# A change to a kernel

A Trainium2 kernel in raw Bass. Each change is traced through the code before it is run; then its result is given, and at the end why.

## The inputs

From the reference program:

~~~python
D_MODEL = 1024
BATCH = 1
SEQ = 512
DEPTH = 2
CTX_LEN = 256
GRID_W = 64
MIX_W = D_MODEL
N_GROUPS = 4
GROUP_W = MIX_W // N_GROUPS
IN_W = 8 * GROUP_W
NA_HEADS = 4
NA_HEAD_DIM = GROUP_W // NA_HEADS
NA_ROWS = 8
NA_COLS = 16
CONV_K = 3
FOURIER_HEADS = 4
FOURIER_DIM = GROUP_W // FOURIER_HEADS
S5_CH = 16
S5_GROUPS = GROUP_W // S5_CH
S5_STATE = 64
PEER_HEADS = 8
PEER_KEYS = 128
PEER_EXPERTS = PEER_KEYS * PEER_KEYS
PEER_TOPK = 16
PEER_QDIM = 256
PEER_HALF = PEER_QDIM // 2
PEER_CHUNK = 128
N_MOD = 6
EPS = 1e-6
NEG = -1e30
kernel_name = "hybrid_natten_conv_fnet_s5_peer_dit"
_drawn_inputs = setup_inputs
def setup_inputs(seed: int = 0) -> dict:
    key = jax.random.key(seed)
    ks = iter(jax.random.split(key, 40))
    f32 = jnp.float32
    def nrm(shape, s):
        return jax.random.normal(next(ks), shape, f32) * s
    D = D_MODEL
    n_idx = jnp.arange(S5_STATE, dtype=f32)
    return {
        "x": nrm((BATCH, SEQ, D), 1.0),
        "c": nrm((BATCH, D), 1.0),
        "ctx": nrm((BATCH, CTX_LEN, D), 1.0),
        "c_ctx": nrm((D,), 1.0),
        "ada_w": nrm((DEPTH, D, N_MOD * D), 0.5 * D ** -0.5),
        "ada_b": nrm((DEPTH, N_MOD * D), 0.02),
        "norm1_g": 1.0 + nrm((DEPTH, D), 0.02),
        "norm2_g": 1.0 + nrm((DEPTH, D), 0.02),
        "w_in": nrm((DEPTH, D, IN_W), D ** -0.5),
        "na_rpb": nrm((DEPTH, NA_HEADS, 2 * NA_ROWS - 1, 2 * NA_COLS - 1), 0.02),
        "conv_w": nrm((DEPTH, CONV_K, GROUP_W), CONV_K ** -0.5),
        "s5_a_re": -0.5 + nrm((DEPTH, 2, S5_GROUPS, S5_STATE), 0.01),
        "s5_a_im": math.pi * n_idx + nrm((DEPTH, 2, S5_GROUPS, S5_STATE), 0.01),
        "s5_b_re": nrm((DEPTH, 2, S5_GROUPS, S5_STATE, S5_CH), (2.0 * S5_CH) ** -0.5),
        "s5_b_im": nrm((DEPTH, 2, S5_GROUPS, S5_STATE, S5_CH), (2.0 * S5_CH) ** -0.5),
        "s5_c_re": nrm((DEPTH, 2, S5_GROUPS, S5_CH, S5_STATE), (2.0 * S5_STATE) ** -0.5),
        "s5_c_im": nrm((DEPTH, 2, S5_GROUPS, S5_CH, S5_STATE), (2.0 * S5_STATE) ** -0.5),
        "s5_log_dt": jax.random.uniform(next(ks), (DEPTH, 2, S5_GROUPS), f32,
                                        minval=math.log(1e-3), maxval=math.log(1e-1)),
        "s5_d": nrm((DEPTH, GROUP_W), 1.0),
        "s5_w_glu": nrm((DEPTH, GROUP_W, GROUP_W), GROUP_W ** -0.5),
        "grp_g": 1.0 + nrm((DEPTH, N_GROUPS, GROUP_W), 0.02),
        "w_out": nrm((DEPTH, MIX_W, D), MIX_W ** -0.5),
        "peer_wq": nrm((DEPTH, D, PEER_HEADS * PEER_QDIM), D ** -0.5),
        "peer_keys": nrm((DEPTH, PEER_HEADS, 2, PEER_KEYS, PEER_HALF), PEER_HALF ** -0.5),
        "peer_u": nrm((DEPTH, PEER_EXPERTS, D), D ** -0.5),
        "peer_v": nrm((DEPTH, PEER_EXPERTS, D), 1.0),
        "final_g": 1.0 + nrm((D,), 0.02),
    }
def setup_inputs(seed=0):
    import zlib
    import numpy as np
    out = dict(_drawn_inputs(seed))
    spreads = {}
    factors = {}
    for name, (base, spread) in spreads.items():
        noise = np.random.default_rng([zlib.crc32(name.encode()), seed]).standard_normal(out[name].shape)
        drawn = base * np.exp(spread * noise) if base else spread * noise
        out[name] = __import__('jax').numpy.asarray(drawn.astype(out[name].dtype))
    for name, factor in factors.items():
        out[name] = (out[name] * factor).astype(out[name].dtype)
    return out
~~~

## The kernel

This version passes the check below. Parts that the changes do not touch are left out, as marked.

~~~python
import math
from contextlib import ExitStack
import numpy as np
import concourse.bass as bass
from concourse import mybir
F32 = mybir.dt.float32
U32 = mybir.dt.uint32
ALU = mybir.AluOpType
ACT = mybir.ActivationFunctionType
AX = mybir.AxisListType
P = 128
D = 1024
KC = D // P
SEQ, CTX = 512, 256
TOK = SEQ + CTX
NT, NTL = TOK // P, SEQ // P
# ... lines 17 to 19 left out
NH, DH = 4, 64
GRID_W, ROWS = 64, SEQ // 64
# ... lines 22 to 25 left out
PH, PK, TOPK = 8, 128, 16
HALVES = 2 * PH
# ... lines 28 to 32 left out
        self.sem, self.n = sem, 0
    def on(self, ins, by=1):
        ins.then_inc(self.sem, by)
        self.n += by
        return self.n
def done(eng, signal, ins):
    eng.wait_ge(signal.sem, signal.on(ins))
class Machine:
    def __init__(self, nc, ctx):
# ... lines 42 to 45 left out
        self.x = ctx.enter_context(nc.sbuf_tensor("x_stream", [P, NT, D], F32))
        self.ident = ctx.enter_context(nc.sbuf_tensor("ident", [P, P], F32))
# ... lines 48 to 50 left out
        self.gate2 = ctx.enter_context(nc.sbuf_tensor("gate2_rows", [P, 2, D], F32))
        self.h = ctx.enter_context(nc.sbuf_tensor("h_tok", [P, NT, D], F32))
# ... lines 53 to 55 left out
        self.big = ctx.enter_context(nc.sbuf_tensor("big", [P, HALVES * TOK], F32))
        self.bank = [ctx.enter_context(nc.psum_tensor(f"bank{i}", [P, 512], F32)) for i in range(8)]
    def part(self, first, pattern, **sizes):
# ... lines 59 to 61 left out
class Stage:
    def __init__(self, m, last=False):
        self.m, self.nc, self.stack, self.last = m, m.nc, ExitStack(), last
# ... lines 65 to 69 left out
    def sem(self, name):
        sem = self.stack.enter_context(self.nc.semaphore(name))
        self.m.spent.append(sem.num)
        return Signal(sem)
    def sb(self, name, shape, dtype=F32):
        return self.stack.enter_context(self.nc.sbuf_tensor(f"{name}_{self.m.stages}", shape, dtype))
    def block(self):
        return self.stack.enter_context(self.nc.Block(no_gpsimd_drain=not self.last))
def bcast(ap, shape):
    return ap.broadcast_to(shape)
# ... lines 80 to 85 left out
def stage_load(m, a):
    nc = m.nc
    with Stage(m) as s:
        loads, c_in, c_out = s.sem("loads_done"), s.sem("cond_loaded"), s.sem("silu_done")
# ... lines 90 to 92 left out
        def _(sp):
            c_in.on(sp.dma_start(raw[:, :, :], a["cond"]), 16)
            loads.on(sp.dma_start(m.x[:, :NTL, :], a["x"].rearrange("(t p) d -> p t d", p=P)), 16)
            loads.on(sp.dma_start(m.x[:, NTL:, :], a["ctx"].rearrange("(t p) d -> p t d", p=P)), 16)
            loads.on(sp.dma_start(m.ident[:, :], a["ident"]), 16)
            loads.on(sp.dma_start(m.pick[:, :, :], a["pick"]), 16)
            loads.on(sp.dma_start(m.iota[:, :], a["iota"]), 16)
            sp.wait_ge(loads.sem, loads.n)
# ... lines 101 to 104 left out
def stage_modulation(m, a, l, rows, ht):
    nc = m.nc
    NB = N_MOD * D // 512
    W = 3
    with Stage(m) as s:
        ring = m.part(0, "w k n", w=W, k=KC, n=512)
        mod = s.sb("mod", [2, N_MOD, D])
        bias = m.h[0:2, :, :]
# ... lines 113 to 118 left out
        biasv = bias[:, :, :].rearrange("a j d -> a (j d)")
# ... lines 120 to 122 left out
        def _(sp):
            for r in range(2):
                small.on(sp.dma_start(bias[r:r + 1, :, :].rearrange("a j d -> a (j d)"), a["ada_b"][l:l + 1, :]), 16)
# ... lines 126 to 135 left out
        def _(pe):
# ... lines 137 to 145 left out
            for st in range(2):
                for b in range(NB):
                    n = st * NB + b
                    if n >= 4:
                        pe.wait_ge(cp.sem, n - 3)
                    bc.on(nc.tensor.matmul(m.bank[4 + n % 4][:, :], m.pick[:, st, :], modv[:, 512 * b:512 * b + 512],
# ... lines 152 to 164 left out
        def _(act):
            for n in range(2 * NB):
                st, b = divmod(n, NB)
                act.wait_ge(bc.sem, n + 1)
                dst = rowv[:, st, 512 * b:512 * b + 512] if b < 10 else m.gate2[:, st, 512 * (b - 10):512 * (b - 9)]
                cp.on(nc.scalar.activation(dst, m.bank[4 + n % 4][:, :], ACT.Copy))
class Norm:
    def __init__(self, s, m, rows, sc, sh, ht, tiles, banks, junk=None):
        self.m, self.rows, self.sc, self.sh, self.ht, self.tiles, self.banks = m, rows, sc, sh, ht, tiles, banks
        self.junk, self.ssq = junk or s.sb("squares", [P, D]), s.sb("ssq", [P, NT])
        self.squared, self.mean, self.root, self.h_done, self.turned, self.copied, self.scaled = (
            s.sem(n) for n in ("squares_done", "mean_done", "root_done", "h_done", "h_transposed", "hT_copied", "h_scaled"))
    def scalar(self, act):
        m, n, ssq = self.m, len(self.tiles), self.ssq
        for t in self.tiles:
            done(act, self.squared, m.nc.scalar.activation(self.junk[:, :], m.x[:, t, :], ACT.Square,
                                                           accum_out=ssq[:, t:t + 1]))
        act.wait_ge(self.mean.sem, 2)
        self.root.on(m.nc.scalar.activation(ssq[:, :n], ssq[:, :n], ACT.Sqrt))
        for i, t in enumerate(self.tiles):
            for c in range(2):
                act.wait_ge(self.turned.sem, 2 * i + c + 1)
                bank = m.bank[self.banks[(2 * i + c) % len(self.banks)]]
                self.copied.on(m.nc.scalar.activation(self.ht[:, 4 * c:4 * c + 4, t * P:(t + 1) * P],
                                                      bank[:, :].rearrange("p (k n) -> p k n", k=4), ACT.Copy))
    def vector(self, dve):
        m, n, ssq, V = self.m, len(self.tiles), self.ssq, self.m.nc.vector
        dve.wait_ge(self.squared.sem, n)
        done(dve, self.mean, V.tensor_scalar(ssq[:, :n], ssq[:, :n], 1.0 / D, EPS, ALU.mult, ALU.add))
        self.mean.on(V.reciprocal(ssq[:, :n], ssq[:, :n]))
        dve.wait_ge(self.root.sem, 1)
        for t in self.tiles:
            st = t // NTL
            done(dve, self.scaled, V.scalar_tensor_tensor(out=m.h[:, t, :], in0=m.x[:, t, :], scalar=ssq[:, t:t + 1],
                                                          in1=self.rows[:, st, self.sc, :], op0=ALU.mult, op1=ALU.mult))
            self.h_done.on(V.tensor_tensor(m.h[:, t, :], m.h[:, t, :], self.rows[:, st, self.sh, :], ALU.add))
        dve.wait_ge(self.h_done.sem, n)
    def tensor(self, pe):
        m, banks = self.m, self.banks
        for i, t in enumerate(self.tiles):
            pe.wait_ge(self.h_done.sem, i + 1)
            for c in range(2):
                u = 2 * i + c
                if u >= len(banks):
                    pe.wait_ge(self.copied.sem, u - len(banks) + 1)
                for k in range(4):
                    last = m.nc.tensor.transpose(m.bank[banks[u % len(banks)]][:, k * P:(k + 1) * P],
                                                 m.h[:, t, (4 * c + k) * P:(4 * c + k + 1) * P], m.ident[:, :])
                self.turned.on(last)
        pe.wait_ge(self.copied.sem, 2 * len(self.tiles))
class Project:
    def __init__(self, s, m, w_view, groups, ht, places, banks):
        self.m, self.w, self.groups, self.ht, self.places, self.banks = m, w_view, groups, ht, places, banks
        self.loaded = [s.sem(f"w_loaded{j}") for j in range(len(places))]
        self.used, self.multiplied, self.copied = s.sem("w_used"), s.sem("product_done"), s.sem("product_copied")
        self.u_pe = self.u_act = 0
    def outs(self, g):
        _col, dst, feat, spans = self.groups[g]
        if feat:
            return [(dst[:, b, t0:t0 + n], b, t0, n) for b in range(2) for t0, n in spans]
        return [(dst[:, t, :], None, t * P, GW) for t in spans]
    def sync(self, sp):
        W = len(self.places)
        for g, (col, *_r) in enumerate(self.groups):
            if g >= W:
                sp.wait_ge(self.used.sem, g - W + 1)
            self.loaded[g % W].on(sp.dma_start(self.places[g % W], self.w[:, :, GW * col:GW * (col + 1)]), 16)
    def tensor_group(self, pe, g):
        nc, W, NB = self.m.nc, len(self.places), len(self.banks)
        w = self.places[g % W]
        pe.wait_ge(self.loaded[g % W].sem, 16 * (g // W + 1))
        for _dst, b, t0, n in self.outs(g):
            if self.u_pe >= NB:
                pe.wait_ge(self.copied.sem, self.u_pe - NB + 1)
            bank = self.m.bank[self.banks[self.u_pe % NB]]
            for k in range(KC):
                lhs, rhs = (self.ht[:, k, t0:t0 + P], w[:, k, :]) if b is None \
                    else (w[:, k, b * P:(b + 1) * P], self.ht[:, k, t0:t0 + n])
                last = nc.tensor.matmul(bank[:, :n], lhs, rhs, start=(k == 0), stop=(k == KC - 1))
            self.multiplied.on(last)
            self.u_pe += 1
        pe.wait_ge(self.multiplied.sem, self.u_pe)
        self.used.on(pe.nop())
    def scalar_group(self, act, g):
        for dst, _b, _t0, n in self.outs(g):
            act.wait_ge(self.multiplied.sem, self.u_act + 1)
            bank = self.m.bank[self.banks[self.u_act % len(self.banks)]]
            self.copied.on(self.m.nc.scalar.activation(dst, bank[:, :n], ACT.Copy))
            self.u_act += 1
def stage_inputs(m, a, l, rows, groups, w_view, ht, seeds, tmp, wide, lc, base):
    nc = m.nc
    with Stage(m) as s:
        norm = Norm(s, m, rows, SC1, SH1, ht, list(range(NT)), (0, 1, 2, 3))
        w = s.sb("w_ring", [P, 2, KC, GW])
        proj = Project(s, m, w_view, groups, ht, [w[:, j, :, :] for j in range(2)], (4, 5, 6, 7))
        s5 = S5Weights(s, m, a, l, seeds, tmp, wide, lc, base)
        block = s.block()
        @block.sync
        def _(sp):
            s5.sync(sp)
            proj.sync(sp)
        @block.scalar
        def _(act):
            norm.scalar(act)
            for g in range(len(groups)):
                proj.scalar_group(act, g)
        @block.vector
        def _(dve):
            norm.vector(dve)
            s5.vector(dve)
        @block.tensor
        def _(pe):
# ... lines 277 to 282 stand in the diff
    with Stage(m) as s:
        bias = s.sb("pos_bias", [P, NH, 16, GRID_W])
        falling = ht[:, 0:6, :].rearrange("p k t -> p (k t)")[:, 0:NH * 16 * GRID_W] \
# ... lines 286 to 303 stand in the diff
            loads.on(sp.dma_start(flip[:, :], a["flip"]), 16)
            for h in range(NH):
                for half in range(2):
                    src = bass.AP(tensor=a["rpb"].tensor,
                                  offset=((l * NH + h) * rows + 1 - half) * pad,
                                  ap=[[1, GRID_W], [pad, 16], [1, GRID_W]])
# ... lines 310 to 406 stand in the diff
    nc = m.nc
    with Stage(m) as s:
        z = s.sb("conv_z", [P, 2, TOK + 4])
        w = s.sb("conv_w", [P, 2, 3])
        loads, ch, fin = s.sem("conv_w_loaded"), s.sem("conv_chain"), s.sem("conv_done")
        tp, cp = s.sem("conv_transposed"), s.sem("conv_copied")
        spans = spans_of(tiles)
        block = s.block()
        @block.sync
        def _(sp):
            loads.on(sp.dma_start(w[:, :, :], a["conv_w"][l]), 16)
        @block.vector
        def _(dve):
            for n in range(2):
                ch.on(nc.vector.memset(z[:, n, :], 0.0))
            dve.wait_ge(ch.sem, ch.n)
            dve.wait_ge(loads.sem, 16)
            for f in range(2):
                for st, t0, n in spans:
                    z0 = t0 + 1 + 2 * st
                    t = slice(t0, t0 + n)
                    done(dve, ch, nc.vector.tensor_tensor(z[:, f, z0:z0 + n], cc[:, f, t], cx[:, f, t], ALU.mult))
                    done(dve, ch, nc.vector.tensor_scalar(cx[:, f, t], z[:, f, z0 - 1:z0 - 1 + n], w[:, f, 0:1], None, ALU.mult))
                    for j in (1, 2):
                        done(dve, ch, nc.vector.scalar_tensor_tensor(out=cx[:, f, t], in0=z[:, f, z0 - 1 + j:z0 - 1 + j + n],
                                                                     scalar=w[:, f, j:j + 1], in1=cx[:, f, t],
                                                                     op0=ALU.mult, op1=ALU.add))
                    fin.on(nc.vector.tensor_tensor(cx[:, f, t], cx[:, f, t], cb[:, f, t], ALU.mult))
        @block.tensor
        def _(pe):
            pe.wait_ge(fin.sem, 2 * len(spans))
            for i, t in enumerate(tiles):
                for f in range(2):
                    last = nc.tensor.transpose(m.bank[i][:, f * P:(f + 1) * P], cx[:, f, t * P:(t + 1) * P], m.ident[:, :])
                tp.on(last)
        @block.scalar
        def _(act):
            for i, t in enumerate(tiles):
                act.wait_ge(tp.sem, i + 1)
                cp.on(nc.scalar.activation(y[:, t, GW:2 * GW], m.bank[i][:, 0:GW], ACT.Copy))
def stage_fourier(m, a, fz, y, tiles):
    nc = m.nc
    with Stage(m) as s:
        tab = [s.sb("dft_lat", [P, NTL, 2, SEQ]), s.sb("dft_ctx", [P, NT - NTL, 2, CTX])]
        ch = s.sb("dft_channels", [P, 2, P])
        pf = s.sb("dft_positions", [P, 2, 2, TOK])
        loads, mm, cp, om, oc = (s.sem(n) for n in ("dft_loaded", "pos_mm", "pos_copied", "chan_mm", "four_copied"))
        spans = spans_of(tiles)
        block = s.block()
        first = [(st, t0, n, f, c) for st, t0, n in spans for f in range(2) for c in range(2)]
        @block.sync
        def _(sp):
            loads.on(sp.dma_start(ch[:, :, :], a["dft_chan"]), 16)
            loads.on(sp.dma_start(tab[0][:, :, :, :], a["dft_lat"]), 16)
            if len(spans) > 1:
                loads.on(sp.dma_start(tab[1][:, :, :, :], a["dft_ctx"]), 16)
        @block.tensor
        def _(pe):
            pe.wait_ge(loads.sem, loads.n)
            for i, (st, t0, n, f, c) in enumerate(first):
                if i >= 4:
                    pe.wait_ge(cp.sem, i - 3)
                for lt in range(n // P):
                    last = nc.tensor.matmul(m.bank[i % 4][:, :n], fz[:, t0 // P + lt, f * P:(f + 1) * P],
                                            tab[st][:, lt, c, :], start=(lt == 0), stop=(lt == n // P - 1))
                mm.on(last)
            pe.wait_ge(cp.sem, len(first))
            for i, t in enumerate(tiles):
                if i >= 4:
                    pe.wait_ge(oc.sem, i - 3)
                for f in range(2):
                    for c in range(2):
                        last = nc.tensor.matmul(m.bank[4 + i % 4][:, f * P:(f + 1) * P], pf[:, f, c, t * P:(t + 1) * P],
                                                ch[:, c, :], start=(c == 0), stop=(c == 1))
                om.on(last)
        @block.scalar
        def _(act):
            for i, (st, t0, n, f, c) in enumerate(first):
                act.wait_ge(mm.sem, i + 1)
                cp.on(nc.scalar.activation(pf[:, f, c, t0:t0 + n], m.bank[i % 4][:, :n], ACT.Copy))
            for i, t in enumerate(tiles):
                act.wait_ge(om.sem, i + 1)
                oc.on(nc.scalar.activation(y[:, t, 2 * GW:3 * GW], m.bank[4 + i % 4][:, 0:GW], ACT.Copy))
# ... lines 490 to 492 left out
class S5Weights:
    def __init__(self, s, m, a, l, seeds, tmp, wide, lc, base):
# ... lines 495 to 501 left out
        self.loads, self.chain, self.placed = s.sem("s5_loaded"), s.sem("s5_chain"), s.sem("s5_placed")
    def sync(self, sp):
        a, l = self.a, self.l
        self.loads.on(sp.dma_start(self.pr[:, :, :], a["s5_params"][l]), 16)
        self.loads.on(sp.dma_start(self.bw[:, :, :, :], a["s5_b"][l]), 16)
        self.loads.on(sp.dma_start(self.cw[:, :, :, :], a["s5_c"][l]), 16)
    def vector(self, dve):
        V = self.m.nc.vector
        ch, wd, loads, K = self.chain, self.placed, self.loads, 10
# ... lines 511 to 513 left out
        def tt(o, x, z, op):
            done(dve, ch, V.tensor_tensor(o, x, z, op))
        def ts(o, x, s1, op0, s2=None, op1=None):
            done(dve, ch, V.tensor_scalar(o, x, s1, s2, op0, op1) if op1 else V.tensor_scalar(o, x, s1, None, op0))
        def stt(o, x, c, z, op0, op1):
            done(dve, ch, V.scalar_tensor_tensor(out=o, in0=x, scalar=c, in1=z, op0=op0, op1=op1))
# ... lines 520 to 530 left out
        dve.wait_ge(loads.sem, loads.n)
# ... lines 532 to 537 left out
        done(dve, ch, V.reciprocal(dt, dt))
# ... lines 539 to 565 left out
        done(dve, ch, V.reciprocal(den, den))
# ... lines 567 to 574 left out
        wide_f = lambda f: bcast(f.unsqueeze(2), [P, UNITS, 16])
# ... lines 576 to 604 left out
        done(dve, ch, V.memset(base[:, 0, :, 0:1], 1.0))
        done(dve, ch, V.memset(base[:, 1, :, 0:1], 0.0))
        n, j = 1, 0
        while n < BASE:
            c0, s0 = base[:, 0, :, 0:n], base[:, 1, :, 0:n]
            E = [bcast(seeds[:, j, q, :].unsqueeze(2), [P, UNITS, n]) for q in range(2)]
# ... lines 611 to 616 left out
def stage_s5(m, a, l, u, y, tiles, seeds, radius, wide, lc, base, ht):
    nc = m.nc
    order = [d * 8 + 4 * f + j for f in range(2) for d in range(2) for j in range(4)]
    with Stage(m) as s:
        tab = ht[:, 0:4, :].rearrange("p (a c) t -> p a c t", a=2)
        bu = ht[:, 4:8, :].rearrange("p (a c) t -> p a c t", a=2)
        wr, g_, pr = (m.part(i, "q t", q=q, t=TOK) for i, q in ((0, 2), (2 * TOK, 2), (4 * TOK, 4)))
        yf = m.part(8 * TOK, "f t", f=2, t=TOK)
        gl, sg = (m.part(10 * TOK + i * 2 * GW, "f n", f=2, n=GW) for i in (0, 1))
# ... lines 626 to 628 left out
        loads, tp, lbc, tb, bm, be, ch, pd, ym, tch = (s.sem(n) for n in (
# ... lines 630 to 637 left out
        def _(sp):
            loads.on(sp.dma_start(dsk[:, :], a["s5_d"][l]), 16)
            loads.on(sp.dma_start(gl, a["s5_w_glu"][l].rearrange("(f p) n -> p f n", p=P)), 16)
        @block.gpsimd
        def _(pool):
            G = nc.gpsimd
            for i, un in enumerate(order):
# ... lines 645 to 648 left out
                done(pool, tch, G.tensor_copy(sn[:, 0:BASE], base[:, 1, un, :]))
                n, j = BASE, BASE.bit_length() - 1
                while n < TOK:
                    w = min(n, TOK - n)
                    E = [seeds[:, j, q, un:un + 1] for q in range(3)]
                    for out, a0, e0, a1, e1 in ((c, c, 0, sn, 2), (sn, c, 1, sn, 0)):
                        tch.on(G.tensor_scalar(tt_[:, 0, :w], a0[:, 0:w], E[e0], 1.0, ALU.mult, ALU.mult))
                        done(pool, tch, G.tensor_scalar(tt_[:, 1, :w], a1[:, 0:w], E[e1], 1.0, ALU.mult, ALU.mult))
                        last = G.tensor_tensor(out[:, n:n + w], tt_[:, 0, :w], tt_[:, 1, :w], ALU.add)
                        if n + w < TOK or out is c:
                            done(pool, tch, last)
# ... lines 660 to 662 left out
        def _(pe):
            for d in range(2):
                for f in range(2):
                    for c in range(2):
                        k = 4 * d + 2 * f + c
                        last = nc.tensor.transpose(m.bank[k // 4][:, (k % 4) * P:(k % 4 + 1) * P],
                                                   wide[:, d, f, c, :, :].rearrange("p j h -> p (j h)"), m.ident[:, :])
                tp.on(last)
            pe.wait_ge(lbc.sem, 2)
            def drives(i):
# ... lines 673 to 677 left out
                if d == 0:
                    cx_, lt = u[q, f, SEQ:TOK], u[q, f, 0:SEQ]
                else:
                    cx_ = bass.AP(tensor=u.tensor, offset=u[q, f, TOK - 1:TOK].offset, ap=[u[q, f, 0:1].ap[0], [-1, CTX]])
                    lt = bass.AP(tensor=u.tensor, offset=u[q, f, SEQ - 1:SEQ].offset, ap=[u[q, f, 0:1].ap[0], [-1, SEQ]])
                D_ = drive[i % 2]
                for c in range(2):
                    lhs = lb[q, 4 * d + 2 * f + c, :]
                    nc.tensor.matmul(D_[2][:, c * CTX:(c + 1) * CTX], lhs, cx_, start=True, stop=True)
                    last = nc.tensor.matmul(D_[c][:, :], lhs, lt, start=True, stop=True)
                bm.on(last)
            def readout(i):
# ... lines 690 to 692 left out
                lat, cx_ = ((CTX, 0), (0, SEQ))[d]
                if i == 8:
                    pe.wait_ge(sk.sem, 2)
                for q in range(4):
# ... lines 697 to 699 left out
                    nc.tensor.matmul(read_lat[o, :], lhs, pr[:, q, lat:lat + SEQ], start=first, stop=last_)
                    last = nc.tensor.matmul(read_ctx[o, 0:CTX], lhs, pr[:, q, cx_:cx_ + CTX], start=first, stop=last_)
# ... lines 702 to 708 left out
            pe.wait_ge(loads.sem, loads.n)
            for i, t in enumerate(tiles):
# ... lines 711 to 716 left out
                for f in range(2):
                    last = nc.tensor.transpose(m.bank[2 + i % 2][:, f * P:(f + 1) * P], pr[:, f, t * P:(t + 1) * P],
                                               m.ident[:, :])
                gt.on(last)
        @block.scalar
        def _(act):
            for k in range(2):
                act.wait_ge(tp.sem, k + 1)
                lbc.on(act.activation(lb[:, 4 * k:4 * k + 4, :], m.bank[k][:, :].rearrange("p (b n) -> p b n", b=4), ACT.Copy))
            for i in range(UNITS):
# ... lines 727 to 729 left out
                for c in range(2):
                    act.activation(bu[:, i % 2, c, 0:CTX], drive[i % 2][2][:, c * CTX:(c + 1) * CTX], ACT.Copy)
                    last = act.activation(bu[:, i % 2, c, CTX:TOK], drive[i % 2][c][:, :], ACT.Copy)
# ... lines 733 to 737 left out
            for i, t in enumerate(tiles):
# ... lines 739 to 743 left out
        def _(dve):
            V = nc.vector
            dve.wait_ge(loads.sem, loads.n)
            for i, un in enumerate(order):
# ... lines 748 to 756 left out
                done(dve, ch, V.tensor_tensor(g_[:, 1, :], b[:, 0, :], sn, ALU.mult))
                ch.on(V.tensor_tensor(wr[:, 0, :], wr[:, 0, :], g_[:, 0, :], ALU.add))
                done(dve, ch, V.tensor_tensor(wr[:, 1, :], wr[:, 1, :], g_[:, 1, :], ALU.subtract))
                r = bcast(radius[:, un:un + 1], [P, TOK])
# ... lines 761 to 766 left out
                out = [pr[:, q, :] if un < 8 else reversed_columns(pr, q, TOK) for q in range(4)]
# ... lines 768 to 771 left out
                if i in (7, 15):
                    f = i // 8
                    dve.wait_ge(ym.sem, i + 1)
                    sk.on(V.scalar_tensor_tensor(out=yf[:, f, 0:SEQ], in0=u[:, f, 0:SEQ], scalar=dsk[:, f:f + 1],
                                                 in1=read_lat[:, :], op0=ALU.mult, op1=ALU.add))
                    sk.on(V.scalar_tensor_tensor(out=yf[:, f, SEQ:TOK], in0=u[:, f, SEQ:TOK], scalar=dsk[:, f:f + 1],
                                                 in1=read_ctx[:, 0:CTX], op0=ALU.mult, op1=ALU.add))
            for i, t in enumerate(tiles):
# ... lines 780 to 782 left out
def stage_merge(m, a, l, rows, y, yt, tiles):
    nc = m.nc
    n = len(tiles)
    with Stage(m) as s:
        w = m.part(0, "k d", k=KC, d=D)
        gg = s.sb("group_gains", [P, D])
        junk, ssq = s.sb("g_squares", [P, GW]), s.sb("g_ssq", [P, NT, 4])
        prod = s.sb("gated", [P, D])
        w_in, g_in = s.sem("w_out_loaded"), s.sem("gains_loaded")
        sq, ms, rt, yn, tp, ev, mm, add = (s.sem(x) for x in ("g_squares_done", "g_mean", "g_root", "y_normed",
# ... lines 793 to 799 left out
        def _(act):
            for t in tiles:
                for g in range(4):
                    done(act, sq, nc.scalar.activation(junk[:, :], y[:, t, g * GW:(g + 1) * GW], ACT.Square,
                                                       accum_out=ssq[:, t, g:g + 1]))
            act.wait_ge(ms.sem, 2)
            rt.on(nc.scalar.activation(ssq[:, :n, :], ssq[:, :n, :], ACT.Sqrt))
            for i, t in enumerate(tiles):
                for c in range(2):
                    act.wait_ge(tp.sem, 2 * i + c + 1)
                    ev.on(nc.scalar.activation(yt[:, 4 * c:4 * c + 4, t * P:(t + 1) * P],
                                               m.bank[(2 * i + c) % 4][:, :].rearrange("p (k n) -> p k n", k=4),
                                               ACT.Copy))
        @block.vector
        def _(dve):
            V = nc.vector
            dve.wait_ge(sq.sem, 4 * n)
            done(dve, ms, V.tensor_scalar(ssq[:, :n, :], ssq[:, :n, :], 1.0 / GW, EPS, ALU.mult, ALU.add))
            ms.on(V.reciprocal(ssq[:, :n, :], ssq[:, :n, :]))
# ... lines 819 to 825 left out
            for i, t in enumerate(tiles):
                for c in range(2):
                    dve.wait_ge(mm.sem, 2 * i + c + 1)
                    cols = slice(512 * c, 512 * c + 512)
                    done(dve, add, V.tensor_tensor(prod[:, cols], m.bank[4 + (2 * i + c) % 4][:, :],
                                                   rows[:, t // NTL, G1, cols], ALU.mult))
                    add.on(V.tensor_tensor(m.x[:, t, cols], m.x[:, t, cols], prod[:, cols], ALU.add))
        @block.tensor
        def _(pe):
            for i, t in enumerate(tiles):
                pe.wait_ge(yn.sem, 4 * (i + 1))
                for c in range(2):
# ... lines 838 to 840 left out
                    for k in range(4):
                        last = nc.tensor.transpose(m.bank[u % 4][:, k * P:(k + 1) * P],
                                                   y[:, t, (4 * c + k) * P:(4 * c + k + 1) * P], m.ident[:, :])
                    tp.on(last)
            pe.wait_ge(w_in.sem, 16)
            for i, t in enumerate(tiles):
# ... lines 847 to 857 left out
def stage_peer(m, a, l, rows, ht, w_view, tiles):
    nc = m.nc
    uv = a[f"peer_uv{l}"]
    with Stage(m) as s:
        ring = m.ring[:, :].rearrange("p (r d) -> p r d", r=RING)
        qt = m.part(0, "b t", b=HALVES, t=TOK)
        prod = s.sb("gated_experts", [P, D])
        norm = Norm(s, m, rows, SC2, SH2, ht, tiles, (0, 1, 2, 3), junk=prod)
        spans = [(0, SEQ), (SEQ, CTX)][:1 if len(tiles) <= NTL else 2]
        proj = Project(s, m, w_view, [(h, qt[:, 2 * h:2 * h + 2, :], True, spans) for h in range(PH)], ht,
                       [rows[:, st, SH1:SC1 + 1, :].rearrange("p j (k n) -> p (j k) n", n=GW) for st in range(2)],
                       (4, 5, 6, 7))
        keys = s.sb("keys_T", [P, HALVES, PK])
# ... lines 871 to 890 left out
        gathered, before = m.gathered, m.gathered[0].n
        ready, dots, gel, dg, used = (s.sem(x) for x in ("idx_ready", "dots_done", "gelu_done", "diag_done", "pair_used"))
        ch, issued, begun, acc_free = s.sem("topk_chain"), s.sem("pairs_begun"), s.sem("topk_begun"), s.sem("acc_free")
        qc, sc, tk = s.sem("q_staged"), s.sem("scores_done"), s.sem("scores_read")
        ex, exi = s.sem("gates_exp"), s.sem("gates_shifted")
# ... lines 896 to 907 left out
        def topk_half(dve, t, h, z):
            c = chain(dve)
            if z == 0:
                dve.wait_ge(sc.sem, t * PH + (h + 1))
# ... lines 912 to 921 left out
        def topk_cross(dve, t, h):
            c = chain(dve)
            c(V.tensor_tensor(cand[:, :].rearrange("p (i j) -> p i j", i=TOPK),
                              bcast(best[:, 0, :].unsqueeze(2), [P, TOPK, TOPK]),
                              bcast(best[:, 1, :].unsqueeze(1), [P, TOPK, TOPK]), ALU.add))
# ... lines 927 to 932 left out
        def topk_index(dve, t, h):
# ... lines 934 to 937 left out
            for z in range(2):
                c(V.tensor_tensor(hot[:, z, :, :], bcast(splitf[:, z, :].unsqueeze(2), [P, TOPK, TOPK]),
                                  bcast(m.iota[:, :].unsqueeze(1), [P, TOPK, TOPK]), ALU.is_equal))
                c(V.tensor_tensor(hot[:, z, :, :], hot[:, z, :, :],
                                  bcast(bif[:, z, :].unsqueeze(1), [P, TOPK, TOPK]), ALU.mult))
                c(V.tensor_reduce(out=half[:, z, :], in_=hot[:, z, :, :], axis=AX.X, op=ALU.add))
            c(V.scalar_tensor_tensor(out=idx_next[:, h * TOPK:(h + 1) * TOPK], in0=half[:, 0, :], scalar=float(PK),
                                     in1=half[:, 1, :], op0=ALU.mult, op1=ALU.add))
        def topk_part(dve, t, part):
            h, k = divmod(part, 4)
# ... lines 948 to 953 left out
        def gates_shift(dve, t):
            exi.on(V.tensor_tensor(gate_next[:, :, :], top[:, :, :], bcast(top[:, :, 0:1], [P, PH, TOPK]),
                                   ALU.subtract))
        def gates_norm(dve, t):
            c = chain(dve)
            dve.wait_ge(ex.sem, t + 1)
            c(V.tensor_reduce(out=red[:, :, 0:1], in_=gate_next[:, :, :], axis=AX.X, op=ALU.add))
            c(V.reciprocal(red[:, :, 1:2], red[:, :, 0:1]))
            c(V.tensor_tensor(gate_next[:, :, :], gate_next[:, :, :], bcast(red[:, :, 1:2], [P, PH, TOPK]), ALU.mult))
        HALF = SLOTS // 2
        def publish(eng, part):
            c = slice(part * HALF, (part + 1) * HALF)
            ready.on(V.tensor_copy(idx[:, c], idx_next[:, c]))
        def pool_tile(pool, t):
            for p in range(PAIRS):
# ... lines 969 to 972 left out
                for j in range(2):
                    sl = 2 * p + j
                    nc.gpsimd.indirect_dma_start(ring[:, sl % RING, :], None, uv,
                                                 bass.IndirectOffsetOnAxis(ap=idx[:, sl:sl + 1], axis=0)) \
                      .then_inc(gathered[sl % RING].sem, 16)
        def vector_tile(dve, t, stream, with_next):
# ... lines 979 to 982 left out
            def spread(p):
                dve.wait_ge(gel.sem, t * PAIRS + (p + 1))
                dve.wait_ge(used.sem, t * PAIRS + (PRIME + p - 1))
                for j in range(2):
                    last = V.tensor_scalar(diag[:, p % 2, j, :], m.ident[:, :], act_[:, p % 2, j:j + 1],
                                           gate[:, 2 * p + j:2 * p + j + 1], ALU.mult, ALU.mult)
                dg.on(last)
            for p in range(PAIRS):
                dve.wait_ge(dots.sem, t * PAIRS + (p + 1))
                for j in range(2):
                    sl = 2 * p + j
                    dve.wait_ge(gathered[sl % RING].sem, t * (16 * SLOTS // RING) + (before + 16 * (sl // RING + 1)))
                    last = V.tensor_tensor_reduce(out=junk[:, j, :], in0=ring[:, sl % RING, 0:D], in1=hcur[:, :], scale=1.0,
                                                  scalar=0.0, op0=ALU.mult, op1=ALU.add, accum_out=dot[:, p % 2, j:j + 1])
# ... lines 997 to 1015 left out
        def stage_scores_act(act, t, h):
            act.wait_ge(tk.sem, t * PH + (h + 1))
            qc.on(nc.scalar.activation(qs[:, h % 2, :, :], qt[:, 2 * h:2 * h + 2, bass.ds(t * P, P)], ACT.Copy))
# ... lines 1019 to 1026 left out
        def exp_gates(act, t):
            act.wait_ge(exi.sem, t + 1)
            ex.on(nc.scalar.activation(gate_next[:, :, :], gate_next[:, :, :], ACT.Exp))
        def scores(pe, t, h):
            pe.wait_ge(qc.sem, t * PH + (h + 1))
            for z in range(2):
                last = nc.tensor.matmul(m.bank[2 + h % 2][:, z * PK:(z + 1) * PK], qs[:, h % 2, z, :],
                                        keys[:, 2 * h + z, :], start=True, stop=True)
            sc.on(last)
        def tensor_tile(pe, t, with_next):
            for p in range(PAIRS):
                if with_next and p % 4 == 0 and p < 4 * PH:
                    scores(pe, t + 1, p // 4)
# ... lines 1040 to 1048 left out
        turn = min(n - 1, NTL)
        def every_tile(eng, body):
            with eng.Fori(0, turn) as t:
                body(t, 0, True)
            for t in range(turn, n):
                body(t, t // NTL, t + 1 < n)
        @block.sync
        def _(sp):
            sp.dma_start(keys[:, :, :], a["peer_keys"][l]).then_inc(k_in.sem, 16)
            proj.sync(sp)
        @block.gpsimd
        def _(pool):
            every_tile(pool, lambda t, st, nxt: pool_tile(pool, t))
# ... lines 1062 to 1064 left out
        def _(dve):
# ... lines 1066 to 1069 left out
            for part in range(4 * PH):
                topk_part(dve, 0, part)
# ... lines 1072 to 1074 left out
            every_tile(dve, lambda t, st, nxt: vector_tile(dve, t, st, nxt))
        @block.scalar
        def _(act):
# ... lines 1078 to 1083 left out
            every_tile(act, lambda t, st, nxt: scalar_tile(act, t, nxt))
        @block.tensor
        def _(pe):
            norm.tensor(pe)
            for h in range(PH):
# ... lines 1089 to 1091 left out
                scores(pe, 0, h)
            pe.sem_inc(used.sem, PRIME)
            every_tile(pe, lambda t, st, nxt: tensor_tile(pe, t, nxt))
def stage_final(m, a, out):
    nc = m.nc
    with Stage(m, last=True) as s:
        fg, junk, ssq = s.sb("final_gain", [P, D]), s.sb("f_squares", [P, D]), s.sb("f_ssq", [P, NTL])
        g_in, sq, ms, rt, fo, st = (s.sem(x) for x in ("final_gain_loaded", "f_squares_done", "f_mean", "f_root",
# ... lines 1100 to 1102 left out
        def _(sp):
            sp.dma_start(fg[:, :], a["final_g"].broadcast_to([P, D])).then_inc(g_in.sem, 16)
            for t in range(NTL):
                sp.wait_ge(fo.sem, t + 1)
                sp.dma_start(out[t * P:(t + 1) * P, :], m.h[:, t, :]).then_inc(st.sem, 16)
            sp.wait_ge(st.sem, 16 * NTL)
        @block.scalar
        def _(act):
            for t in range(NTL):
                done(act, sq, nc.scalar.activation(junk[:, :], m.x[:, t, :], ACT.Square, accum_out=ssq[:, t:t + 1]))
# ... lines 1113 to 1115 left out
        def _(dve):
            dve.wait_ge(sq.sem, NTL)
            done(dve, ms, nc.vector.tensor_scalar(ssq[:, :], ssq[:, :], 1.0 / D, EPS, ALU.mult, ALU.add))
            ms.on(nc.vector.reciprocal(ssq[:, :], ssq[:, :]))
            dve.wait_ge(rt.sem, 1)
            dve.wait_ge(g_in.sem, 16)
            for t in range(NTL):
                fo.on(nc.vector.scalar_tensor_tensor(out=m.h[:, t, :], in0=m.x[:, t, :], scalar=ssq[:, t:t + 1],
                                                     in1=fg[:, :], op0=ALU.mult, op1=ALU.mult))
def build(nc, a, out, until=None):
# ... lines 1126 to 1130 left out
    with ExitStack() as ctx:
        m = Machine(nc, ctx)
        go(stage_load, m, a)
        every = list(range(NT))
        spans = [(0, SEQ), (SEQ, CTX)]
        for l in range(DEPTH):
            tiles = every if l < DEPTH - 1 else every[:NTL]
            out_spans = spans[:2 if l < DEPTH - 1 else 1]
            view = lambda w: w[l].rearrange("(k p) n -> p k n", p=P)
            ht = m.ring[:, 0:KC * TOK].rearrange("p (k t) -> p k t", k=KC)
            rows = m.ring[:, KC * TOK:].rearrange("p (s j d) -> p s j d", s=2, j=N_MOD - 1)
# ... lines 1142 to 1145 left out
            q, k, cb, cc, cx, su = (m.part(i * 2 * TOK, "f t", f=2, t=TOK) for i in (0, 1, 2, 3, 4, 7))
            v, fz = (m.part(i * 2 * TOK, "t n", t=NT, n=GW) for i in (5, 6))
# ... lines 1148 to 1162 left out
def constants():
    i = np.arange(TOPK)
    col = np.arange(GRID_W)
    start = np.clip(col - 8, 0, GRID_W - 16)
    ok = (col[None, :] >= start[:, None]) & (col[None, :] < start[:, None] + 16)
    mask = np.where(ok, 0.0, -1e30).astype(np.float32)
    def dft(n, scale):
        w = 2 * np.pi * (np.outer(np.arange(n), np.arange(n)) % n) / n
        return np.cos(w) * scale, np.sin(w) * scale
    def positions(n):
        t = np.stack(dft(n, 1 / math.sqrt(n * DH)), 1).astype(np.float32)
        return np.ascontiguousarray(t.reshape(n // P, P, 2, n).transpose(1, 0, 2, 3))
    chan = np.zeros((P, 2, P), np.float32)
    c, sn = dft(DH, 1.0)
    for b in range(2):
        r = slice(b * DH, (b + 1) * DH)
# ... lines 1179 to 1182 left out
    for b in range(2):
        turn[b * GRID_W:(b + 1) * GRID_W, b * GRID_W:(b + 1) * GRID_W] = np.eye(GRID_W)[::-1]
    return {
        "ident": np.eye(P, dtype=np.float32), "pick": pick, "flip": turn,
        "iota": np.tile(i.astype(np.float32), (P, 1)),
        "col_mask": np.concatenate([mask, mask]),
        "dft_lat": positions(SEQ), "dft_ctx": positions(CTX), "dft_chan": chan,
    }
def layouts(x, c, ctx, c_ctx, ada_w, ada_b, norm1_g, norm2_g, w_in, na_rpb, conv_w, s5_a_re, s5_a_im, s5_b_re,
# ... lines 1192 to 1197 left out
    log_dt = np.repeat(s5_log_dt[..., None], DH, axis=-1)
    rpb = np.zeros((L, NH, 17, 2 * GRID_W - 1), np.float32)
    rpb[:, :, 1:16, 48:79] = na_rpb
    return {
# ... lines 1202 to 1211 left out
        **{f"peer_uv{l}": np.concatenate([peer_u[l], peer_v[l]], axis=-1) for l in range(L)},
        "final_g": final_g[None, :],
    }
def kernel(**inputs):
# ... lines 1216 to 1222 left out
    out = nc.dram_tensor("out", (SEQ, D), F32, kind="ExternalOutput").ap()
    build(nc, aps, out)
    r = run_bass_kernel_spmd(nc, [{f"in_{n}": v for n, v in arrays.items()}], core_ids=[0])
    return r.results[0]["out"].reshape(1, SEQ, D)
~~~

## The check

Each version is built for the chip and then run in the instruction-level simulator with its race detector on. The run must end, and the outputs must be finite and agree with the reference within bounds. A version can fail by a data race, a semaphore race, a deadlock, NaN or inf, wrong values, a read of memory that it has not written, or a refusal by the build. The simulator fills memory that was never written with NaN and refuses most reads of bytes that still belong to an earlier tile. The race detector takes semaphore waits and drains, with what follows from them, as order. Queue order serves between TensorE's matmuls and transposes, except in the row-tile case below; on another engine it does not order a compute instruction's write after an earlier compute instruction's read, whatever the distance. It also counts as data races, when nothing orders them, two engines on one PSUM bank and 32-partition quadrant, reads included; two matmuls from different row tiles of one tiling mode into one bank and quadrant; and two Pool instructions in which different Q7 cores both read or both write the same 16 partitions, the cores being counted from each operand's start partition. A wait on an engine's compute instruction covers its earlier compute instructions. Most reads of SBUF or PSUM bytes last written under another tensor's name are refused, padding included.

## Change 1, to the kernel above

~~~diff
--- before.py
+++ after.py
@@ -277,6 +277,7 @@
             norm.tensor(pe)
             for g in range(len(groups)):
                 proj.tensor_group(pe, g)
+SCORE_BUFS = 3
 def stage_attention(m, a, l, qt, kt, v, y, tiles, ht):
     nc = m.nc
     scale = DH ** -0.5
@@ -286,18 +287,21 @@
             .rearrange("p (h j c) -> p h j c", h=NH, j=16)
         flip = s.sb("flip", [P, P])
         mask = s.sb("col_mask", [P, GRID_W])
-        sc = s.sb("scores", [P, 2, TOK])
+        sc = s.sb("scores", [P, SCORE_BUFS, TOK])
         pt = s.sb("probs_T", [P, 2, TOK])
-        st = s.sb("softmax_stats", [P, 2, 4])
+        st = s.sb("softmax_stats", [P, 4, 4])
         loads, biased, turned = s.sem("bias_loaded"), s.sem("bias_masked"), s.sem("bias_turned")
         sm, tp, om = s.sem("scores_mm"), s.sem("probs_transposed"), s.sem("out_mm")
-        sb_, mx, od = s.sem("scores_biased"), s.sem("max_done"), s.sem("out_done")
+        sb_, mx, rc, od = s.sem("scores_biased"), s.sem("max_done"), s.sem("sum_inverted"), s.sem("out_done")
         ex, pc = s.sem("exp_done"), s.sem("probsT_copied")
-        todo = [(t, h) for t in tiles for h in range(NH)]
+        context = [(t, h) for t in tiles[NTL:] for h in range(NH)]
+        todo = context + [(t, h) for t in tiles[:NTL] for h in range(NH)]
+        n_ctx, N = len(context), len(todo)
         pad, rows = 2 * GRID_W - 1, 17
         block = s.block()
-        def keys(t):
-            return (0, TOK) if t < NTL else (SEQ, CTX)
+        scaled = [sum(1 + (t < NTL) for t, _h in todo[:i + 1]) for i in range(N)]
+        def turned_bank(i, part):
+            return m.bank[4 + (2 * i + part) % 3]
         @block.sync
         def _(sp):
             loads.on(sp.dma_start(mask[:, :], a["col_mask"]), 16)
@@ -310,97 +314,121 @@
                     loads.on(sp.dma_start(falling[64 * half:64 * half + 64, h, :, :], src), 16)
         @block.vector
         def _(dve):
-            dve.wait_ge(loads.sem, loads.n)
-            for b in range(2 * NH):
-                h, j = b // 2, 8 * (b % 2)
-                dve.wait_ge(turned.sem, b + 1)
-                biased.on(nc.vector.tensor_tensor(bias[:, h, j:j + 8, :],
-                                                  m.bank[b][:, :].rearrange("p (j c) -> p j c", j=8),
-                                                  bcast(mask[:, :].unsqueeze(1), [P, 8, GRID_W]), ALU.add))
-            dve.wait_ge(biased.sem, 2 * NH)
+            def mask_bias():
+                dve.wait_ge(loads.sem, loads.n)
+                for b in range(2 * NH):
+                    h, j = b // 2, 8 * (b % 2)
+                    dve.wait_ge(turned.sem, b + 1)
+                    biased.on(nc.vector.tensor_tensor(bias[:, h, j:j + 8, :],
+                                                      m.bank[4 + b % 3][:, :].rearrange("p (j c) -> p j c", j=8),
+                                                      bcast(mask[:, :].unsqueeze(1), [P, 8, GRID_W]), ALU.add))
+                dve.wait_ge(biased.sem, 2 * NH)
             def finish(i):
                 t, h = todo[i]
+                dve.wait_ge(ex.sem, i + 1)
+                rc.on(nc.vector.reciprocal(st[:, i % 4, 2:3], st[:, i % 4, 1:2]))
                 dve.wait_ge(om.sem, i + 1)
-                done(dve, od, nc.vector.reciprocal(st[:, i % 2, 2:3], st[:, i % 2, 1:2]))
-                od.on(nc.vector.tensor_scalar(y[:, t, h * DH:(h + 1) * DH], m.bank[6 + i % 2][:, 0:DH],
-                                              st[:, i % 2, 2:3], None, ALU.mult))
+                dve.wait_ge(rc.sem, rc.n)
+                od.on(nc.vector.tensor_scalar(y[:, t, h * DH:(h + 1) * DH], m.bank[7][:, 0:DH], st[:, i % 4, 2:3], None,
+                                              ALU.mult))
             for i, (t, h) in enumerate(todo):
+                if i == n_ctx:
+                    mask_bias()
                 dve.wait_ge(sm.sem, i + 1)
-                if i >= 2:
-                    finish(i - 2)
-                k0, n = keys(t)
+                if i >= SCORE_BUFS:
+                    dve.wait_ge(tp.sem, i - SCORE_BUFS + 1)
+                k = i % SCORE_BUFS
                 if t < NTL:
                     j0 = 7 - 2 * t
                     sb_.on(nc.vector.scalar_tensor_tensor(
-                        out=sc[:, i % 2, 0:SEQ], in0=m.bank[i % 2][:, :], scalar=scale,
-                        in1=bias[:, h, :, :].rearrange("p j c -> p (j c)")[:, (j0) * GRID_W:(j0 + 8) * GRID_W],
+                        out=sc[:, k, 0:SEQ], in0=m.bank[i % 2][:, :], scalar=scale,
+                        in1=bias[:, h, :, :].rearrange("p j c -> p (j c)")[:, j0 * GRID_W:(j0 + 8) * GRID_W],
                         op0=ALU.mult, op1=ALU.add))
-                sb_.on(nc.vector.tensor_scalar(sc[:, i % 2, SEQ:TOK], m.bank[2 + i % 2][:, 0:CTX], scale, None, ALU.mult))
+                sb_.on(nc.vector.tensor_scalar(sc[:, k, SEQ:TOK], m.bank[2 + i % 2][:, 0:CTX], scale, None, ALU.mult))
                 dve.wait_ge(sb_.sem, sb_.n)
-                mx.on(nc.vector.tensor_reduce(out=st[:, i % 2, 0:1], in_=sc[:, i % 2, k0:TOK], axis=AX.X,
-                                              op=ALU.max, negate=True))
-            for i in (len(todo) - 2, len(todo) - 1):
+                if i >= 4:
+                    dve.wait_ge(od.sem, i - 3)
+                mx.on(nc.vector.tensor_reduce(out=st[:, i % 4, 0:1], in_=sc[:, k, (0 if t < NTL else SEQ):TOK],
+                                              axis=AX.X, op=ALU.max, negate=True))
+                if i >= 2:
+                    finish(i - 2)
+            for i in range(N - 2, N):
                 finish(i)
         @block.scalar
         def _(act):
             def copy_t(i):
                 t, _h = todo[i]
                 act.wait_ge(tp.sem, i + 1)
+                if i >= 2:
+                    act.wait_ge(om.sem, i - 1)
                 if t < NTL:
-                    nc.scalar.activation(pt[:, i % 2, 0:SEQ], m.bank[4][:, :], ACT.Copy)
-                pc.on(nc.scalar.activation(pt[:, i % 2, SEQ:TOK], m.bank[5][:, 0:CTX], ACT.Copy))
+                    pc.on(nc.scalar.activation(pt[:, i % 2, 0:SEQ], turned_bank(i, 0)[:, :], ACT.Copy))
+                else:
+                    pc.on(act.nop())
+                pc.on(nc.scalar.activation(pt[:, i % 2, SEQ:TOK], turned_bank(i, 1)[:, 0:CTX], ACT.Copy))
             for i, (t, h) in enumerate(todo):
-                k0, n = keys(t)
+                if i >= 2:
+                    copy_t(i - 2)
+                k0 = 0 if t < NTL else SEQ
                 act.wait_ge(mx.sem, i + 1)
-                if i >= 2:
-                    act.wait_ge(od.sem, 2 * (i - 1))
-                ex.on(nc.scalar.activation(sc[:, i % 2, k0:TOK], sc[:, i % 2, k0:TOK], ACT.Exp,
-                                           bias=st[:, i % 2, 0:1], accum_out=st[:, i % 2, 1:2]))
-                if i >= 1:
-                    copy_t(i - 1)
-            copy_t(len(todo) - 1)
+                ex.on(nc.scalar.activation(sc[:, i % SCORE_BUFS, k0:TOK], sc[:, i % SCORE_BUFS, k0:TOK], ACT.Exp,
+                                           bias=st[:, i % 4, 0:1], accum_out=st[:, i % 4, 1:2]))
+            copy_t(N - 2)
+            copy_t(N - 1)
         @block.tensor
         def _(pe):
+            def turn_bias():
+                pe.wait_ge(loads.sem, loads.n)
+                for b in range(2 * NH):
+                    h, j = b // 2, 8 * (b % 2)
+                    if b >= 3:
+                        pe.wait_ge(biased.sem, b - 2)
+                    turned.on(nc.tensor.matmul(m.bank[4 + b % 3][:, :], flip[:, :],
+                                               falling[:, h, j:j + 8, :].rearrange("p j c -> p (j c)"),
+                                               start=True, stop=True))
+                pe.wait_ge(biased.sem, 2 * NH)
             def scores(i):
                 t, h = todo[i]
                 r = slice(DH * (h % 2), DH * (h % 2) + DH)
                 if i >= 2:
-                    pe.wait_ge(mx.sem, i - 1)
+                    pe.wait_ge(sb_.sem, scaled[i - 2])
                 q = qt[r, h // 2, t * P:(t + 1) * P]
                 if t < NTL:
                     nc.tensor.matmul(m.bank[i % 2][:, :], q, kt[r, h // 2, 0:SEQ], start=True, stop=True)
                 sm.on(nc.tensor.matmul(m.bank[2 + i % 2][:, 0:CTX], q, kt[r, h // 2, SEQ:TOK], start=True, stop=True))
+            def transpose(i):
+                t, _h = todo[i]
+                pe.wait_ge(ex.sem, i + 1)
+                if i >= 1:
+                    pe.wait_ge(pc.sem, 2 * i - 1)
+                for n in range(0 if t < NTL else NTL, NT):
+                    dst = turned_bank(i, n // NTL)[:, (n % NTL) * P:(n % NTL + 1) * P]
+                    last = nc.tensor.transpose(dst, sc[:, i % SCORE_BUFS, n * P:(n + 1) * P], m.ident[:, :])
+                tp.on(last)
             def weighted(i):
                 t, h = todo[i]
                 tiles_k = range(NT) if t < NTL else range(NTL, NT)
-                pe.wait_ge(pc.sem, i + 1)
-                if i >= 2:
-                    pe.wait_ge(od.sem, 2 * (i - 1))
+                pe.wait_ge(pc.sem, 2 * (i + 1))
+                if i >= 1:
+                    pe.wait_ge(od.sem, i)
                 for n, kt_ in enumerate(tiles_k):
-                    last = nc.tensor.matmul(m.bank[6 + i % 2][:, 0:DH], pt[:, i % 2, kt_ * P:(kt_ + 1) * P],
+                    last = nc.tensor.matmul(m.bank[7][:, 0:DH], pt[:, i % 2, kt_ * P:(kt_ + 1) * P],
                                             v[:, kt_, h * DH:(h + 1) * DH], start=(n == 0), stop=(n == len(tiles_k) - 1))
                 om.on(last)
-            pe.wait_ge(loads.sem, loads.n)
-            for b in range(2 * NH):
-                h, j = b // 2, 8 * (b % 2)
-                turned.on(nc.tensor.matmul(m.bank[b][:, :], flip[:, :],
-                                           falling[:, h, j:j + 8, :].rearrange("p j c -> p (j c)"),
-                                           start=True, stop=True))
-            pe.wait_ge(biased.sem, 2 * NH)
+            if not n_ctx:
+                turn_bias()
             scores(0)
-            for i, (t, h) in enumerate(todo):
-                if i + 1 < len(todo):
-                    scores(i + 1)
-                pe.wait_ge(ex.sem, i + 1)
-                if i >= 1:
-                    pe.wait_ge(pc.sem, i)
-                for kt_ in range(0 if t < NTL else NTL, NT):
-                    dst = m.bank[4][:, kt_ * P:(kt_ + 1) * P] if kt_ < NTL else m.bank[5][:, (kt_ - NTL) * P:(kt_ - NTL + 1) * P]
-                    last = nc.tensor.transpose(dst, sc[:, i % 2, kt_ * P:(kt_ + 1) * P], m.ident[:, :])
-                tp.on(last)
+            scores(1)
+            for i in range(N):
+                if i + 2 < N:
+                    scores(i + 2)
                 if i >= 1:
                     weighted(i - 1)
-            weighted(len(todo) - 1)
+                transpose(i)
+                if i == n_ctx - 2:
+                    pe.wait_ge(pc.sem, 2 * (i + 1))
+                    turn_bias()
+            weighted(N - 1)
 def spans_of(tiles):
     return [(0, 0, SEQ)] + ([(1, SEQ, CTX)] if len(tiles) > NTL else [])
 def stage_conv(m, a, l, cb, cc, cx, y, tiles):
~~~

### Trace

1. Inventory of the diff, in its order.
- `SCORE_BUFS = 3` is a new constant. `sc` grows from 2 to 3 slots of 768 fp32, and `st` from 2 to 4 slots.
- A new semaphore `rc` appears. `todo` puts the context pairs first, and `scaled` and `turned_bank` (banks 4 to 6) are new.
- Vector: the masking moves into `mask_bias`, run at `i == n_ctx` on banks 4 to 6. `finish` increments `rc` and then `od` once, reads bank 7, and moves after the max. New waits on `tp`, `od` and `ex`.
- Scalar: `copy_t` runs two pairs late, increments `pc` twice, with a nop for context part 0, and waits on `om`.
- Tensor: `turn_bias` on banks 4 to 6, `scores` two ahead released by `sb_`, `transpose` after `weighted(i - 1)`, single output bank 7.

2. Space. `sc` adds 3072 B per partition and `st` 32 B. The stage then holds bias 16384 + flip 512 + mask 256 + sc 9216 + pt 6144 + st 64 = 32576 B. `stage_fourier` holds 16384 + 4096 + 1024 + 12288 = 33792 B. The calls in `build` are left out, so the persistent tensors around each stage cannot be compared line by line. The printed sums show no excess.

3. Counts. With six tiles, `n_ctx` = 8 and N = 24. `scaled[0]` = 1, `scaled[7]` = 8, `scaled[8]` = 10, `scaled[9]` = 12. The vector loop increments `sb_` once per context pair and twice per latent pair, so these match. With four tiles, `n_ctx` = 0, N = 16 and `scaled[0]` = 2.

4. Score banks. `scores(2)` writes banks 0 and 2 after `sb_ >= scaled[0]`, the scaling of pair 0. `scores(9)` waits for `scaled[7]` = 8, and `scores(10)` for 10, both scalings of pair 8. While the vector engine reads one parity, TensorE writes the other. Row tiles: rows are 0-63 for even `h` and 64-127 for odd `h`; NH = 4 makes the parity of `h` that of `i`, so each score bank only ever sees one row tile.

5. Score slots. Pair 3 writes slot 0 after `tp >= 1`, pair 10 slot 1 after `tp >= 8`, pair 23 slot 2 after `tp >= 21`. Each is the transpose of pair i-3, which itself waited for `ex` of that pair, which waited for `mx`. The scaling, max, exp and transpose of the old owner are therefore all behind the write.

6. Stats slots. Before `mx` of pair 4, the vector engine waits `od >= 1`, so `finish(0)` is complete, and it had waited `ex >= 1`. Column 0's old read, column 1's old read by the reciprocal and column 2's old read are all covered. The exp of pair 4 overwrites column 1 only after `mx >= 5`, which carries that order. The reciprocal of pair i runs at trip i+2, after `od >= i - 1`. At the tail, `finish(23)` follows trip 23's `od >= 20`, which covers its slot's former owner 19. Is the reciprocal visible to the multiply? `dve.wait_ge(rc.sem, rc.n)` stands between.

7. Transposed banks. Pair 0 has (4,5), pair 1 (6,4), pair 2 (5,6), pair 3 (4,5). `transpose(1)` would need bank 4 released by part 0 of pair 0; `pc >= 1` says that, and `weighted(0)` just before already waited `pc >= 2`. In general `pc >= 2i` precedes `transpose(i)`, so every former copy is finished and ACT reads none of the three.

8. The nop. The Trainium skill's PSUM page warns that a nop is a sequencer instruction whose increment is no completion signal. Can `pc.on(act.nop())` replace an unfinished copy in the count? The nop of pair i follows `tp >= i + 1`; `transpose(i)` was issued after `weighted(i - 1)` had seen `pc >= 2i`. All earlier `pc` copies are complete by then. The nop makes 2i+1, and only the real copy makes 2i+2, the value `weighted(i)` needs. An exp still in flight counts on `ex`, not `pc`. The count stays unambiguous.

9. `pt` and bank 7. Copy of pair 2 waits `om >= 1`, the reader of slot 0. `weighted(i)` waits `od >= i`, the read of bank 7 by `finish(i - 1)`, and `finish(i)` waits `om >= i + 1`. One bank is enough for that alternation.

10. Bias in the six-tile call. At `i` = 6 TensorE waits `pc >= 14`; ACT reaches `copy_t(6)` in trip 8, after exp 7. Exp 7 needs `mx` 8, which needs `scores(7)`, issued at `i` = 5. Vector trip 7 ends in `finish(5)`, needing `weighted(5)`, issued earlier in TensorE trip 6. So the vector engine reaches `mask_bias` and nothing closes a circle. Pair 6's banks are copied out. `turned` 3 rewrites bank 4 after `biased >= 1`, the last (b = 7, bank 5) after `biased >= 5`, which is b = 4 on bank 5. `biased >= 8` precedes `transpose(7)` on bank 4 (context, part 1). The vector engine waits for `biased` 8 itself before pair 8 reads `bias`.

11. Deadlock in a steady trip, pair 12. DVE trip 12 needs `sm` 13 (`scores(12)`, TensorE trip 10), `tp` 10, `od` 9 (`finish(8)`, DVE trip 10). `finish(10)` needs `weighted(10)`, TensorE trip 11, needing `pc` 22 from `copy_t(10)`, which ACT runs before exp 12, and `od` 10 from `finish(9)`, DVE trip 11. TensorE trip 11 first runs `scores(13)`, needing only `scaled[11]`. No circle. At trip 8, `weighted(7)` wants `od` 7 from `finish(6)`, whose `om` 7 came at TensorE trip 7; and `pc` 16, after exp 8, after `mx` 9, which precedes `finish(6)`. Open path.

12. The tail. TensorE trip 23 runs `weighted(22)`: `pc` 46 from `copy_t(22)`? ACT calls it after exp 23, whose `mx` 24 needs `scores(23)` from trip 21 and `tp` 21. It is reached. `od` 22 is `finish(21)`, in DVE trip 23. `weighted(23)` then needs `copy_t(23)` (`om` 22) and `finish(22)` (`om` 23). All are met.

13. The four-tile call. `turn_bias` runs before `scores(0)` and `mask_bias` at DVE trip 0; `i == -2` never holds. Both sides call once.

14. First reads. Context transposes touch columns 512 to 767 only, into offsets 0 and 128 of part 1; the copy reads 256 columns; `weighted` reads tiles 4 and 5. The max and exp start at SEQ. Nothing unwritten is read. `falling` stays in `ht`, which no instruction of this stage but the loads writes. The operands are the former kinds: one PSUM input per vector instruction, nothing new on GpSimd.

15. Weighing. No fault was followed to a failure. The riskiest access is the reuse of banks 4 to 6 between transposes and bias turning with the nop in the count; `pe.wait_ge(pc.sem, 2 * (i + 1))` and the final `biased` wait close it. The forecast is a pass, with residual doubt in the unprinted space and stage-end code.

Verdict before the run: it passes the check (chance of passing: 92 in 100).

### Result

The version passed the check.

## Why change 1 passed

A near version failed with a data race:

~~~text
PsumBankConflict: PSUM bank conflict (core 0): PE WRITE(bank6) and the earlier Activation READ(bank6) both use PSUM bank 6, partitions 0-31, and nothing orders them: the earlier instruction is Activation instruction #93 and engine PE is only synchronized with Activation instructions through #91.
Prior Instruction I-1951 : ACT Activation out=[dt.float32@probs_T_4_set+1280:[[1536, 128], [1, 256]]] in=[dt.float32@bank6_set:[[512, 128], [1, 256]], 0, 1, 0] func=ActivationFunctionType.Copy  update:S[probsT_copied]++1
[cut]
~~~

From that version to this one:

~~~diff
--- before.py
+++ after.py
@@ -426,5 +426,6 @@
                     weighted(i - 1)
                 transpose(i)
-                if i == n_ctx - 3:
+                if i == n_ctx - 2:
+                    pe.wait_ge(pc.sem, 2 * (i + 1))
                     turn_bias()
             weighted(N - 1)
~~~

The weak point is banks 4 to 6, which hold both the transposed probabilities and the turned bias. For `b` = 0, 1, 2, `turn_bias` has no wait of its own for a reader of the bank, only the one on `loads`, because `biased` is waited only from `b >= 3`.

The near version called it at `i == n_ctx - 3`, trip 5, straight after `transpose(5)`. The message's read goes to `probs_T` offset 1280 = 768 + 512, slot 1 from SEQ, so an odd pair. Its bank is 6, and `turned_bank(5, 1)` is 4 + 11 % 3 = 6, so it is pair 5's copy. The write is likely the matmul of `b` = 2. TensorE had only `pc >= 10` from `weighted(4)`, which covers pair 4's copy; that fits "only synchronized with Activation instructions through #91". Two engines on one bank and quadrant race by the stated check, and the PSUM page calls it a collision.

Here the call stands at trip 6 behind `pe.wait_ge(pc.sem, 2 * (i + 1))`, so `pc >= 14` covers pair 6's copy and all before it. The trip matters too: DVE trip 7 ends in `finish(5)`, which needs `weighted(5)` from TensorE trip 6. At trip 5, `turn_bias` would wait for `biased >= 1` while the vector engine waited for `weighted(5)`, a cycle by the code (not run).

On a chip. No chip run of this version is shown, and a pass in the simulator leaves that open.

The trace in hindsight. The forecast was right. Step 10 decided it: `pc >= 14` before the first bias matmul, and `finish(5)` fed by `weighted(5)` in trip 6; the near version's message bears out the first half. Step 4 is false in part: "`scores(2)` writes banks 0 and 2" is offered with no case named; in the six-tile call pair 2 is a context pair and only bank 2 is written, while both are written in the four-tile call, where `scaled[0]` = 2. The release it claims holds in both. The other numbers recount correctly. Step 2 could not total the space because the tensors around the stage are left out, and step 15 kept that doubt and one on the stage-end code; the pass settles both for this build and check.

To carry over. When PSUM banks are shared between a pipelined loop and a one-off phase moved into it, check that a wait covers the last loop reader before the phase's first unguarded writes, and that at that trip the other engine can reach its half of the phase.
